# A change to a kernel

A Trainium2 kernel in raw Bass. Each change is traced through the code before it is run; then its result is given, and at the end why.

## The inputs

From the reference program:

~~~python
D_MODEL = 2048
BATCH = 1
SEQ = 512
DEPTH = 1
DEC_BATCH = 8
DEC_SEQ = 4
PAST_LEN = 4096
PAGE_SIZE = 128
MIX_WIDTH = D_MODEL
GROUP_WIDTH = MIX_WIDTH // 4
HEAD_DIM = 128
N_HEADS_GRP = GROUP_WIDTH // HEAD_DIM
CHUNK_A = 128
POOL_WINDOWS = (2, 4, 8, 16)
POOL_STATE = max(POOL_WINDOWS) - 1
MLSTM_CHUNK = 64
CONV_W = 3
D_FF = ((8 * D_MODEL // 3) + 127) // 128 * 128
N_MEM = 256
MEM_HEADS = 4
MEM_HEAD_DIM = 128
MEM_WIDTH = MEM_HEADS * MEM_HEAD_DIM
N_IN = 10 * GROUP_WIDTH + 2 * N_HEADS_GRP
EPS = 1e-6
kernel_name = 'hybrid_headgroup_decoder_step'
~~~

The reference program's inputs, by name, type and shape:

~~~text
x_prompt: float32 [1, 512, 2048]
x_sample: float32 [8, 4, 2048]
mem_prompt: float32 [1, 256, 2048]
state_pool: float32 [1, 8, 15, 512]
state_conv: float32 [1, 8, 2, 512]
state_mlstm_c: float32 [1, 8, 4, 128, 128]
state_mlstm_n: float32 [1, 8, 4, 128]
state_mlstm_m: float32 [1, 8, 4]
state_ffn_conv: float32 [1, 8, 2, 11008]
cache_mem_k: float32 [1, 8, 256, 4, 128]
cache_mem_v: float32 [1, 8, 256, 4, 128]
norm_mix: float32 [1, 2048]
w_in: float32 [1, 2048, 5128]
w_s: float32 [1, 4, 128, 128]
b_s: float32 [1, 4, 128]
w_pool: float32 [1, 4, 128, 128]
pool_scale: float32 [1, 512]
b_gate: float32 [1, 8]
mlstm_norm: float32 [1, 512]
w_dconv: float32 [1, 3, 512]
w_out: float32 [1, 2048, 2048]
mem_norm: float32 [1, 2048]
w_kv: float32 [1, 2048, 1024]
norm_cross: float32 [1, 2048]
w_q: float32 [1, 2048, 512]
w_o: float32 [1, 512, 2048]
norm_ffn: float32 [1, 2048]
w_up: float32 [1, 2048, 11008]
w_fconv: float32 [1, 3, 11008]
w_down: float32 [1, 5504, 2048]
final_norm: float32 [2048]
~~~

## The kernel

This version passes the check below. Parts that the changes do not touch are left out, as marked.

~~~python
from contextlib import ExitStack
import numpy as np
import concourse.bass as bass
from concourse import mybir
F32 = mybir.dt.float32
F32R = mybir.dt.float32r
ALU = mybir.AluOpType
ACT = mybir.ActivationFunctionType
AX = mybir.AxisListType
P = 128
D = 2048
KD = D // P
SEQ = 512
NB, NT = 8, 4
NS = NB * NT
T = SEQ + NS
TH = T // 2
H = 4
GW = H * P
NM = 256
MT = NM // P
DFF = 5504
JF = DFF // P
CH = SEQ // P
PST = 15
EPS = 1e-6
SCALE = float(P) ** -0.5
UB = 8
RING = 4
GRP = 8
NG = JF // GRP
REST = JF - NG * GRP
U_MEM, O_MEM = 0, 0
U_GATE, O_GATE = U_MEM + 2 * 8, O_MEM + 8
U_PRE, O_PRE = U_GATE + 2, O_GATE + 1
U_MIX, O_MIX = U_PRE + 2 * 2 * H, O_PRE + 2 * H
MIXERS = "CDAB"
FREE_LO = KD - 2 * H
PAN = 8
U_OUT, O_OUT = U_MIX + 2 * PAN * H, O_MIX + PAN * H
U_Q, O_Q = U_OUT + 2 * KD, O_OUT + KD
U_O, O_O = U_Q + 2 * H, O_Q + H
U_FFN, O_FFN = U_O + KD // 2, O_O + KD
FU, FO = 2 * 2 * GRP + KD, 2 * GRP + KD
U_LAST, O_LAST = U_FFN + NG * FU, O_FFN + NG * FO
U_LDN, O_LDN = U_LAST + 4 * REST, O_LAST + 2 * REST
LDN_UNITS = KD // 2
N_UNITS = U_LDN + LDN_UNITS
Y_PARTS = [[(k, k + 4) for k in range(0, KD, 4)], [(0, 2), (2, 6), (6, 10), (10, 14), (14, 16)]]
ROOT_AT, NORM_AT = 1, 3
WARM_FIRST, WARM_LAST = 9, 12
C_ID, C_ONE, C_TRI = 0, P, 2 * P
C_STRI = 3 * P
C_BLK = C_STRI + NS
C_PF = C_BLK + NB
C_PW = C_PF + 4 * H
C_INV = C_PW + H
C_EPS = C_INV + (PST + 1) * H
N_CST = C_EPS + 2
V_MEM, V_MIX, V_CROSS, V_FFN, V_FIN = [KD * n for n in range(5)]
V_BG = 5 * KD
V_PS = V_BG + 1
V_MN = V_PS + H
V_DC = V_MN + H
N_VEC = V_DC + 3 * H
EP = PST + SEQ
ES = PST + NT
PEXT = EP + NB * ES
CP = 2 + SEQ
CS = 2 + NT
CEXT = CP + NB * CS
CV = CEXT - 2
class Index:
    def __init__(self, const, reg=None, step=0):
        self.const, self.reg, self.step = const, reg, step
    def __add__(self, k):
        return Index(self.const + k, self.reg, self.step)
    def __sub__(self, k):
        return self + (-k)
    def value(self):
        return self.const if self.reg is None else self.reg * self.step + self.const
    def mod(self, m):
        assert self.step % m == 0
        return self.const % m
    def over(self, m):
        assert self.step % m == 0
        return Index(self.const // m, self.reg, self.step // m)
    def times(self, m):
        return Index(self.const * m, self.reg, self.step * m)
class Chain:
    def __init__(self, eng, sem):
        self.eng, self.sem, self.at = eng, sem, Index(0)
    def __call__(self, ins):
        ins.then_inc(self.sem, 1)
        self.at = self.at + 1
        self.eng.wait_ge(self.sem, self.at.value())
    def enter(self, reg, per, first=0):
        self.start, self.per = self.at.const, per
        self.at = Index(self.at.const - first * per, reg, per)
    def leave(self, times, first=0):
        used = self.at.const - (self.start - first * self.per)
        assert used == self.per, f"links in a round: {used}, not {self.per}"
        self.at = Index(self.start + times * self.per)
class Place:
    def __init__(self, at, spans):
        self.at, self.spans = at, [list(s) for s in spans]
    def take(self, name, shape, dt=F32):
        n = -(-int(np.prod(shape[1:])) * 4 // 32) * 32
        for s in self.spans:
            if s[1] - s[0] >= n:
                s[0] += n
                return self.at(name, s[0] - n, shape, dt)
        raise ValueError(f"no room for {name}")
def build(nc, ins, outs):
    ctx = ExitStack()
    with ctx:
        def sem(name):
            return ctx.enter_context(nc.semaphore(name))
        base = -(-nc.sbuf_base // 64) * 64
        def at(name, offset, shape, dt=F32):
            return nc.alloc_sbuf_tensor_at(name, shape, dt, offset=base + offset)
        ACT_B, UNIT_B = KD * T * 4, UB * P * 4
        R_X = 0
        R_AH = R_X + ACT_B
        R_AL = R_AH + ACT_B
        R_Y = R_AL + ACT_B
        R_RAW = R_Y + ACT_B
        R_WH = R_RAW + RING * UNIT_B
        R_WL = R_WH + RING * UNIT_B
        R_CST = R_WL + RING * UNIT_B
        R_VEC = R_CST + -(-N_CST * 4 // 32) * 32
        R_RSTD = R_VEC + -(-N_VEC * 4 // 32) * 32
        R_SQA = R_RSTD + T * 4
        R_MKV = R_SQA + T * 4
        R_FREE = R_MKV + 2 * H * NM * 4
        R_END = (nc.sbuf_usable_end - base) // 32 * 32
        R_SQT = R_END - 2 * T * 4
        x_t = at("x_t", R_X, [P, KD, T])
        a_hi = at("a_hi", R_AH, [P, KD, T], F32R)
        a_lo = at("a_lo", R_AL, [P, KD, T], F32R)
        m_raw = at("m_raw", R_AL, [P, KD, NM])
        y_t = at("y_t", R_Y, [P, KD, T])
        m_hi = at("m_hi", R_Y, [P, KD, NM], F32R)
        m_lo = at("m_lo", R_Y + KD * NM * 4, [P, KD, NM], F32R)
        kc_t = at("kc_t", R_Y, [P, H, NB, NM])
        h_hi = at("h_hi", R_Y, [P, GRP, T], F32R)
        h_lo = at("h_lo", R_Y + GRP * T * 4, [P, GRP, T], F32R)
# ... lines 148 to 150 left out
        w_hi = at("w_hi", R_WH, [P, RING, UB * P], F32R)
        w_lo = at("w_lo", R_WL, [P, RING, UB * P], F32R)
        cst = at("cst", R_CST, [P, N_CST])
        vec = at("vec", R_VEC, [P, N_VEC])
        rstd = at("rstd", R_RSTD, [P, T])
        sq_sum = at("sq_sum", R_SQA, [P, T])
        mk_t = at("mk_t", R_MKV, [P, H, NM])
        mv_t = at("mv_t", R_MKV + H * NM * 4, [P, MT, GW])
        sq_tmp = at("sq_tmp", R_SQT, [P, 2, T])
        vt_mem = at("vt_mem", R_FREE, [P, H, NM])
        rstd_m = rstd[:, 0:NM]
# ... lines 162 to 203 left out
        R_O = R_AL + FREE_LO * T * 4
# ... lines 205 to 213 left out
        R_PAD = [R_SQA, R_RAW - 2 * NB * NS * 4]
# ... lines 215 to 226 left out
        ps_out = ctx.enter_context(nc.psum_tensor("ps_out", [P, 4, 512], F32))
        ps_a = ctx.enter_context(nc.psum_tensor("ps_a", [P, 2, 512], F32))
        ps_b = ctx.enter_context(nc.psum_tensor("ps_b", [P, 2, 512], F32))
        b4, b5, b6, b7 = ps_a[:, 0, :], ps_a[:, 1, :], ps_b[:, 0, :], ps_b[:, 1, :]
# ... lines 231 to 235 left out
        landed = [sem(f"landed{n}") for n in range(RING)]
        hi_ready = sem("hi_ready")
        lo_ready = sem("lo_ready")
        half_used = sem("half_used")
        evacuated = sem("evacuated")
        cst_in = sem("cst_in")
        mem_in = [sem(f"mem_in{n}") for n in range(4)]
        x_in = [sem(f"x_in{n}") for n in range(4)]
        x_back = [sem(f"x_back{n}") for n in range(4)]
        act_hi = sem("act_hi")
        act_lo = sem("act_lo")
        sq_done = sem("sq_done")
        sq_added = sem("sq_added")
        ssq = sem("ssq")
        root = sem("root")
# ... lines 251 to 329 left out
        y_out = sem("y_out")
        stored = sem("stored")
        dve_order = sem("dve_order")
        wall, x_d = ins["wall"], ins["x"]
        scratch = nc.dram_tensor("gate_rows", (H, 3, T), F32, kind="Internal").ap()
        K_MEM, K_MIX, K_Y, K_CROSS, K_FFN = [KD * n for n in range(5)]
        S_MEM, S_MIX, S_CROSS, S_FFN, S_FIN = range(5)
        def y_at(mixer, h):
            return h * 4 + MIXERS.index(mixer)
        def halves(ap):
            return ap.rearrange("p (a b) -> p a b", a=2)
        def out_view(o):
            q = o.mod(2)
            return ps_out[:, 2 * q:2 * q + 2, 0:TH]
        def out_bank(o, n):
            return ps_out[:, 2 * o.mod(2) + n, :]
        def split_place(n):
            if n.reg is None and n.const >= U_LDN + RING:
                return l_hi[:, n.const - U_LDN - RING, :], l_lo[:, n.const - U_LDN - RING, :]
            return w_hi[:, n.mod(RING), :], w_lo[:, n.mod(RING), :]
        def last_bank(i):
            return ps_out[:, (2 * (O_LDN % 2) + i) % 4, 0:TH]
        def half(ap, n):
            return ap[:, n * TH:(n + 1) * TH]
        def smp(ap, before):
            return ap[:, before + SEQ:before + SEQ + NB * (before + NT)].rearrange("p (b t) -> p b t", t=before + NT)
        def by_smp(ap):
            return ap.rearrange("p (b t) -> p b t", t=NT)
        def eps(n=P):
            return cst[0:n, C_EPS:C_EPS + 1]
        block = ctx.enter_context(nc.Block())
        @block.sync
        def _(sp):
            def unit(n):
                sp.dma_start(w_raw[:, n, :], wall[n]).then_inc(landed[n], 16)
            def memory(n):
                sp.dma_start(m_raw[:, 4 * n:4 * n + 4, :], ins["mem"][:, 4 * n:4 * n + 4, :]).then_inc(mem_in[n], 16)
            unit(0)
            sp.dma_start(cst[:, :], ins["cst"]).then_inc(cst_in, 16)
            sp.dma_start(vec[:, :], ins["vec"]).then_inc(cst_in, 16)
            memory(0)
            memory(1)
            unit(1)
            memory(2)
            memory(3)
            unit(2)
            unit(3)
            for n in range(RING, 3 * RING):
                sp.wait_ge(lo_ready, n - RING + 1)
                sp.dma_start(w_raw[:, n % RING, :], wall[n]).then_inc(landed[n % RING], 16)
                if n % 2:
                    m = n // 2 - RING // 2
                    sp.dma_start(x_t[:, 4 * m:4 * m + 4, :], x_d[:, 4 * m:4 * m + 4, :]).then_inc(x_in[m], 16)
            with sp.Fori(3, N_UNITS // RING) as i:
                for j in range(RING):
                    sp.wait_ge(lo_ready, i * RING + (j - RING + 1))
                    sp.dma_start(w_raw[:, j, :], wall[i * RING + j]).then_inc(landed[j], 16)
            for n in range(N_UNITS // RING * RING, N_UNITS):
                sp.wait_ge(lo_ready, n - RING + 1)
                sp.dma_start(w_raw[:, n % RING, :], wall[n]).then_inc(landed[n % RING], 16)
            n_out = 0
            for n in range(2):
                for k, end in Y_PARTS[n]:
                    sp.wait_ge(y_done, n * KD + end)
                    sp.dma_start(outs["y"][:, k:end, n * TH:(n + 1) * TH], x_t[:, k:end, n * TH:(n + 1) * TH])\
                        .then_inc(y_out, 16)
# ... lines 396 to 398 left out
        def _(pool):
            n_stored = [0]
            def store(dst, src):
                pool.dma_start(dst, src).then_inc(stored, 16)
                n_stored[0] += 16
            def squares(group, n):
                if group:
                    pool.wait_ge(ssq, group)
                for k in range(KD):
                    c = group * KD + k
                    pool.wait_ge(sq_done, c + 1)
                    if k == 0:
                        nc.gpsimd.tensor_copy(sq_sum[:, 0:n], sq_tmp[:, c % 2, 0:n]).then_inc(sq_added, 1)
                    else:
                        pool.wait_ge(sq_added, c)
                        nc.gpsimd.tensor_tensor(sq_sum[:, 0:n], sq_sum[:, 0:n], sq_tmp[:, c % 2, 0:n],
                                                ALU.add).then_inc(sq_added, 1)
            squares(S_MEM, NM)
            squares(S_MIX, T)
            pool.wait_ge(evacuated, O_MEM + H)
            store(outs["mem_k"], mk_t[:, :, :])
            pool.wait_ge(mv_ready, MT)
            store(outs["mem_v"], mv_t[:, :, :])
            pool.wait_ge(act_lo, K_Y)
            pool.wait_ge(act_hi, K_Y)
            pool.wait_ge(rstd_ready, S_MIX + 1)
            pool.dma_start(ms_in[:, :], ins["m_smp"]).then_inc(smp_in, 16)
            pool.wait_ge(g_exps, 3)
            pool.dma_start(scratch, r3[:, :, :]).then_inc(rows_out, 16)
            pool.dma_start(outs["m_all"], w_row[:, :]).then_inc(rows_out, 16)
            pool.wait_ge(rows_out, 32)
            pool.wait_ge(g_cols, 2)
            pool.dma_start(n_smp[:, :, :], ins["n_smp"]).then_inc(smp_in, 16)
            def head_loads(h, i):
                pool.dma_start(rows[:, :, :], scratch[h].partition_broadcast(P)).then_inc(rows_in, 16)
                pool.dma_start(c_smp[:, :, :], ins["c_smp"][h]).then_inc(c_in, 16)
                pool.dma_start(bs_t[:, :], ins["b_s"][h].partition_broadcast(P)).then_inc(a_in, 16)
                pool.dma_start(ws_t[:, :], ins["w_s"][h]).then_inc(a_in, 16)
                pool.dma_start(wd_t[:, :], ins["w_s_smp"][h]).then_inc(a_in, 16)
# ... lines 438 to 507 left out
        def _(act):
            def split_hi(n):
                s = n.mod(RING)
                act.wait_ge(landed[s], (n.over(RING) + 1).times(16).value())
                if n.reg is None and n.const >= U_LDN + RING:
                    act.wait_ge(half_used, 2 * U_LDN)
                elif n.reg is not None or n.const >= RING:
                    act.wait_ge(half_used, (n - (RING - 1)).times(2).value())
                nc.scalar.activation(split_place(n)[0], w_raw[:, s, :], ACT.Copy).then_inc(hi_ready, 1)
            def splits(u, n=2):
                for k in range(n):
                    if u.reg is not None or u.const + 2 + k < N_UNITS:
                        split_hi(u + 2 + k)
            def square(c, src, n=T):
                if c >= 2:
                    act.wait_ge(sq_added, c - 1)
                nc.scalar.activation(sq_tmp[:, c % 2, 0:n], src, ACT.Square).then_inc(sq_done, 1)
            def rms_root(group, dst, n=T):
                act.wait_ge(ssq, group + 1)
                nc.scalar.activation(halves(dst), ps_b[:, :, 0:n // 2], ACT.Sqrt, bias=eps(),
                                     scale=1.0 / D).then_inc(root, 1)
            def act_chunks(u, src, dst, gain=None, before={}):
                for k in range(KD):
                    if k in before:
                        before[k]()
                    if k % 4 == 0:
                        act.wait_ge(half_used, 2 * (u - 2) + 1 + k // 4)
                    scale = 1.0 if gain is None else vec[:, gain + k:gain + k + 1]
                    nc.scalar.activation(dst[:, k, :], src[:, k, :], ACT.Copy, scale=scale).then_inc(act_hi, 1)
                    if k % 8 == 7:
                        split_hi(Index(u + 2 + k // 8))
            split_hi(Index(0))
            act.wait_ge(cst_in, 32)
            for k in range(KD):
                if k % 4 == 0:
                    act.wait_ge(mem_in[k // 4], 16)
                nc.scalar.activation(m_hi[:, k, :], m_raw[:, k, :], ACT.Copy,
                                     scale=vec[:, V_MEM + k:V_MEM + k + 1]).then_inc(act_hi, 1)
                square(k, m_raw[:, k, :], NM)
                if k == 7:
                    split_hi(Index(1))
            split_hi(Index(2))
            split_hi(Index(3))
            done = 0
            for o in range(1, 8):
                splits(Index(U_MEM + 2 * o))
                if o == 1:
                    rms_root(S_MEM, rstd_m, NM)
                for k in range(done, min(done + 3, KD) if o > 1 else 0):
                    if k % 4 == 0:
                        act.wait_ge(x_in[k // 4], 16)
                    nc.scalar.activation(a_hi[:, k, :], x_t[:, k, :], ACT.Copy,
                                         scale=vec[:, V_MIX + k:V_MIX + k + 1]).then_inc(act_hi, 1)
                    square(S_MIX * KD + k, x_t[:, k, :])
                    done = k + 1
            splits(Index(U_GATE))
            act.wait_ge(mv_tr, 1)
            for m in range(MT):
                nc.scalar.activation(mv_t[:, m, :], ps_a[:, m, :], ACT.Copy).then_inc(mv_ready, 1)
            rms_root(S_MIX, rstd[:, :])
            def o_or_u(j):
                act.wait_ge(evacuated, O_PRE + j + 1)
                if j < H:
                    y = y_t[:, y_at("C", j), :]
                    nc.scalar.activation(y, y, ACT.Sigmoid).then_inc(o_gate, 1)
                else:
                    y = y_t[:, y_at("A", j - H), :]
                    nc.scalar.activation(y, y, ACT.Gelu_apprx_tanh).then_inc(u_act, 1)
            splits(Index(U_PRE))
            act.wait_ge(f_ready, 1)
            nc.scalar.activation(m_row[:, :], f_row[:, :], ACT.Exp).then_inc(f_exp, 1)
            act.wait_ge(f_exp1, 1)
            nc.scalar.activation(w_row[:, :], m_row[:, :], ACT.Ln).then_inc(f_log, 1)
            for j in range(1, 5):
                splits(Index(U_PRE + 2 * j))
                o_or_u(j - 1)
            act.wait_ge(g_rows, 1)
            nc.scalar.activation(r3[:, 1, :], r3[:, 1, :], ACT.Exp, scale=-1.0).then_inc(g_exps, 1)
            nc.scalar.activation(r3[:, 2, :], w_row[:, :], ACT.Exp, scale=-1.0).then_inc(g_exps, 1)
            nc.scalar.activation(b_row[:, :], b_row[:, :], ACT.Exp).then_inc(g_exps, 1)
            for j in range(5, 8):
# ... lines 589 to 598 left out
                def slot(j):
                    splits(Index(U_MIX + 2 * j, h, 2 * PAN))
# ... lines 601 to 632 left out
            def square_x(first, group, m):
                act.wait_ge(evacuated, (m + (first + 1)).value())
                c = m + group * KD
                act.wait_ge(sq_added, (c - 1).value())
                nc.scalar.activation(sq_tmp[:, c.mod(2), :], x_t[:, m.value(), :], ACT.Square).then_inc(sq_done, 1)
# ... lines 638 to 652 left out
            def exps(i):
                act.wait_ge(topped, i + 1)
                if i >= 2:
                    act.wait_ge(turned, i - 1)
                for h in range(H):
                    nc.scalar.activation(prob[i % 2][:, h, :], ps_score[i % 2][:, h // 2, h % 2 * NM:(h % 2 + 1) * NM],
                                         ACT.Exp, bias=neg_top[i % 2][:, h:h + 1], scale=SCALE,
                                         accum_out=p_sum[i % 2][:, h:h + 1]).then_inc(exped, 1)
            def exps_s():
                act.wait_ge(s_topped, 1)
                nc.scalar.activation(prob_s[:, :], ps_sscore, ACT.Exp, bias=s_neg[:, :], scale=SCALE,
                                     accum_out=s_sum[:, :]).then_inc(s_exped, 1)
# ... lines 665 to 692 left out
            def hidden(u0, j, c, first):
                if not (first and j == 0):
                    splits(u0 + 4 * j)
                if first and j == 0:
                    rms_root(S_FFN, rstd[:, :])
                act.wait_ge(g_conv, (c + 1).value())
                nc.scalar.activation(cv[0][:, 0:CEXT - 2], cv[0][:, 0:CEXT - 2], ACT.Silu).then_inc(g_silu, 1)
                splits(u0 + 4 * j + 2)
                act.wait_ge(h_prod, (c + 1).value())
                nc.scalar.activation(h_hi[:, j, 0:SEQ], cv[0][:, 0:SEQ], ACT.Copy).then_inc(h_hi_done, 1)
                nc.scalar.activation(by_smp(h_hi[:, j, SEQ:T]), smp(cv[0], 2)[:, :, 0:NT], ACT.Copy).then_inc(h_hi_done, 1)
            def group(u0, c0, first=False):
                for j in range(GRP):
                    hidden(u0, j, c0 + j, first)
                for m in range(KD):
                    splits(u0 + 4 * GRP + m, 1)
# ... lines 709 to 713 left out
            def final_root(n):
                act.wait_ge(ssq, S_FIN + n + 1)
                nc.scalar.activation(half(rstd, n), ps_b[:, n, 0:TH], ACT.Sqrt, bias=eps(), scale=1.0 / D).then_inc(root, 1)
            def final_square(i):
                n, m = divmod(i, KD)
                act.wait_ge(evacuated, O_LDN + i + 1)
                c = (S_FIN + n) * KD + m
                act.wait_ge(sq_added, c - 1)
                nc.scalar.activation(sq_tmp[:, c % 2, 0:TH], half(x_t[:, m, :], n), ACT.Square).then_inc(sq_done, 1)
# ... lines 723 to 733 left out
        def _(pe):
            def ident(n=P):
                return cst[0:n, C_ID:C_ID + n]
            def ones(n=P, m=P):
                return cst[0:n, C_ONE:C_ONE + m]
# ... lines 739 to 755 left out
            def free(o):
                if o.reg is not None or o.const >= 2:
                    pe.wait_ge(evacuated, (o - 1).value())
            def output(o, u, hi, lo, n=(2, TH), wait_chunk=None, between=None):
                free(o)
                for v in range(2):
                    if v and between is not None:
                        between()
                    pairs = [(b, UB * v + b, v == 0 and b == 0, v == 1 and b == UB - 1, b % 4 == 3)
                             for b in range(UB)]
                    blocks(o, u + v, pairs, hi, lo, n, wait_chunk)
            def chunk_waits(k0):
                def wait(c):
                    pe.wait_ge(act_hi, k0 + c + 1)
                    pe.wait_ge(act_lo, k0 + c + 1)
                return wait
            def sum_squares(group, n=T):
                pe.wait_ge(sq_added, (group + 1) * KD)
                for k in range(2):
                    m = nc.tensor.matmul(ps_b[:, k, 0:n // 2], ones(), sq_sum[:, k * n // 2:(k + 1) * n // 2],
                                         start=True, stop=True)
                m.then_inc(ssq, 1)
            def keep_warm(n):
                for _ in range(n):
                    nc.tensor.matmul(b4[:, 0:P], ident(), ones(), start=True, stop=True)
            pe.wait_ge(cst_in, 32)
            keep_warm(WARM_FIRST)
            for o in range(8):
                output(Index(O_MEM + o), Index(U_MEM + 2 * o), m_hi, m_lo, (1, NM),
                       chunk_waits(K_MEM) if o == 0 else None, (lambda: sum_squares(S_MEM, NM)) if o == 1 else None)
            output(Index(O_GATE), Index(U_GATE), a_hi, a_lo, wait_chunk=chunk_waits(K_MIX))
            pe.wait_ge(evacuated, O_MEM + 8)
            for h in range(H):
                for m in range(MT):
                    t = nc.tensor.transpose(ps_a[:, m, P * h:P * h + P], vt_mem[:, h, P * m:P * m + P], ident())
            t.then_inc(mv_tr, 1)
            pe.wait_ge(root, S_MEM + 1)
            sum_squares(S_MIX)
            def gates_by_token():
                pe.wait_ge(g_exps, 3)
                pe.wait_ge(mv_ready, MT)
                for q, row in enumerate((a_row, b_row)):
                    for c in range(CH + 1):
                        r = P if c < CH else NS
                        n = (q * (CH + 1) + c) * H
                        t = nc.tensor.transpose(b4[0:r, n:n + H], row[:, P * c:P * c + r], ident(H))
                t.then_inc(g_tr, 1)
            def head(h, i):
                def slot(j):
                    output(i.times(PAN) + (O_MIX + j), i.times(2 * PAN) + (U_MIX + 2 * j), a_hi, a_lo)
# ... lines 806 to 808 left out
                slot(3)
                pe.wait_ge(evacuated, (i.times(PAN) + O_MIX + 3).value())
                for c in range(CH):
                    nc.tensor.transpose(b4[:, P * c:P * c + P], qkv[:, 1, P * c:P * c + P], ident())
# ... lines 813 to 861 left out
                nc.tensor.matmul(b5[:, 0:NS], va_tok[0:NS, CH, :], wd_t[:, :], start=True, stop=True)
                pe.wait_ge(h_root, (i + 1).times(2).value())
                pe.wait_ge(pooled, (i + 1).value())
                pe.wait_ge(wp_in, (i + 1).times(16).value())
                nc.tensor.matmul(b6[:, 0:TH], wp_t[:, :], y_t[:, y_at("B", h), 0:TH], start=True, stop=True)
                nc.tensor.matmul(b7[:, 0:TH], wp_t[:, :], y_t[:, y_at("B", h), TH:T], start=True, stop=True).then_inc(mixed, 1)
            for j in range(2 * H):
                output(Index(O_PRE + j), Index(U_PRE + 2 * j), a_hi, a_lo)
                if j == 6:
                    gates_by_token()
            with pe.Fori(0, H) as h:
                head(h, Index(0, h, 1))
            output(Index(O_OUT), Index(U_OUT), a_hi, a_lo, wait_chunk=chunk_waits(K_Y))
            output(Index(O_OUT + 1), Index(U_OUT + 2), a_hi, a_lo)
            with pe.Fori(1, KD // 2) as m:
                for j in range(2):
                    output(Index(O_OUT + j, m, 2), Index(U_OUT + 2 * j, m, 4), a_hi, a_lo)
            output(Index(O_Q), Index(U_Q), a_hi, a_lo, wait_chunk=chunk_waits(K_CROSS))
            pe.wait_ge(a_done, H)
            pe.wait_ge(b_done, H)
            sum_squares(S_CROSS)
            for m in range(1, H):
                output(Index(O_Q + m), Index(U_Q + 2 * m), a_hi, a_lo)
            pe.wait_ge(evacuated, O_Q + H - 1)
            def scores(i):
                bank = ps_score[i % 2]
                if i >= 2:
                    pe.wait_ge(exped, H * (i - 1))
                for h in range(H):
                    if i == 0 and h == H - 1:
                        pe.wait_ge(evacuated, O_Q + H)
                    m = nc.tensor.matmul(bank[:, h // 2, h % 2 * NM:(h % 2 + 1) * NM], q_t[:, h, P * i:P * i + P],
                                         mk_t[:, h, :], start=True, stop=True)
                m.then_inc(scored, 1)
            def scores_s():
                pe.wait_ge(pad_ready, 1)
                pe.wait_ge(kc_in, 16)
                for b in range(NB):
                    for h in range(H):
                        m = nc.tensor.matmul(ps_sscore[NS * h:NS * h + NS, :], q_pad[h // 2][:, h % 2, NS * b:NS * b + NS],
                                             kc_t[:, h, b, :], start=b == 0, stop=b == NB - 1)
                m.then_inc(s_scored, 1)
            def turn_s():
                pe.wait_ge(s_normed, 1)
                for m in range(MT):
                    t = nc.tensor.transpose(ps_sturn[:, P * m:P * m + P], prob_s[:, P * m:P * m + P], ident())
                t.then_inc(s_turned, 1)
            def value_s():
                pe.wait_ge(s_padded, 1)
                pe.wait_ge(vc_in, 16)
                for b in range(NB):
                    for m in range(MT):
                        for h in range(H):
                            v = nc.tensor.matmul(ps_svalue[NS * h:NS * h + NS, :],
                                                 p_pad[:, m * H + h, NS * b:NS * b + NS], vc_t[:, b, m, P * h:P * h + P],
                                                 start=b == 0 and m == 0, stop=b == NB - 1 and m == MT - 1)
                v.then_inc(s_attended, 1)
# ... lines 919 to 960 left out
            def hidden_waits(c0):
                def wait(c):
                    pe.wait_ge(h_hi_done, (c0 + c + 1).times(2).value())
                    pe.wait_ge(h_lo_done, (c0 + c + 1).times(2).value())
                return wait
            def down2(o, u, wait):
                for m in range(2):
                    free(o + m)
                    blocks(o + m, u + m, [(b, b, b == 0, False, m == 0 and b == 3) for b in range(GRP - 1)],
                           h_hi, h_lo, (2, TH), wait if m == 0 else None)
                for m in range(2):
                    blocks(o + m, u + m, [(GRP - 1, GRP - 1, False, True, True)], h_hi, h_lo, (2, TH),
                           wait if m == 0 else None, late=m == 1)
            def group(u0, o0, c0, first=0):
                for j in range(first, 2 * GRP):
                    output(o0 + j, u0 + 2 * j, a_hi, a_lo)
                down2(o0 + 2 * GRP, u0 + 4 * GRP, hidden_waits(c0))
                for m in range(2, KD):
                    free(o0 + 2 * GRP + m)
                    blocks(o0 + 2 * GRP + m, u0 + 4 * GRP + m, [(b, b, b == 0, b == GRP - 1, b % 4 == 3) for b in range(GRP)],
                           h_hi, h_lo, (2, TH))
# ... lines 982 to 1004 left out
            def final_sum(n):
                pe.wait_ge(sq_added, (S_FIN + n + 1) * KD)
                nc.tensor.matmul(ps_b[:, n, 0:TH], ones(), half(sq_sum, n), start=True, stop=True).then_inc(ssq, 1)
# ... lines 1008 to 1020 left out
        def _(dve):
# ... lines 1022 to 1024 left out
            def splits(u, n=2):
                for k in range(2, n + 2):
                    if u.reg is None and u.const + k >= N_UNITS:
                        continue
                    s = (u + k).mod(RING)
                    dve.wait_ge(hi_ready, (u + k + 1).value())
                    hi, lo = split_place(u + k)
                    tt(lo, w_raw[:, s, :], hi, ALU.subtract).then_inc(lo_ready, 1)
            def chunk_lo(count, dst, src, hi, gain=None):
                dve.wait_ge(act_hi, count + 1)
                if gain is None:
                    tt(dst, src, hi, ALU.subtract).then_inc(act_lo, 1)
                else:
                    stt(dst, src, vec[:, gain:gain + 1], hi, ALU.mult, ALU.subtract).then_inc(act_lo, 1)
            def inv_root(group, r):
                dve.wait_ge(root, group + 1)
                nc.vector.reciprocal(r, r).then_inc(rstd_ready, 1)
                dve.wait_ge(rstd_ready, group + 1)
            def summed(u):
                dve.wait_ge(half_used, (u + 1).times(2).value())
            def evac(o, u, dst):
                summed(u)
                tt(halves(dst), out_view(o), halves(rstd[:, :]), ALU.mult).then_inc(evacuated, 1)
            def evac_ext(o, u, dst, before):
                summed(u)
                tt(dst[:, before:before + TH], out_bank(o, 0)[:, 0:TH], rstd[:, 0:TH], ALU.mult)
                tt(dst[:, before + TH:before + SEQ], out_bank(o, 1)[:, 0:SEQ - TH], rstd[:, TH:SEQ], ALU.mult)
                tt(smp(dst, before)[:, :, before:before + NT], by_smp(out_bank(o, 1)[:, SEQ - TH:TH]),
                   by_smp(rstd[:, SEQ:T]), ALU.mult).then_inc(evacuated, 1)
                dve.wait_ge(evacuated, (o + 1).value())
            def add_to_x(o, m):
                tt(halves(x_t[:, m, :]), out_view(o), halves(x_t[:, m, :]), ALU.add).then_inc(evacuated, 1)
            def conv3(dst, src, taps):
                n = CEXT - 2
                link(ts(dst[:, 0:n], src[:, 0:n], taps(0), None, ALU.mult))
                link(stt(dst[:, 0:n], src[:, 1:n + 1], taps(1), dst[:, 0:n], ALU.mult, ALU.add))
                return stt(dst[:, 0:n], src[:, 2:n + 2], taps(2), dst[:, 0:n], ALU.mult, ALU.add)
            splits(Index(-2), 1)
            dve.wait_ge(cst_in, 32)
            for k in range(KD):
                chunk_lo(K_MEM + k, m_lo[:, k, :], m_raw[:, k, :], m_hi[:, k, :], V_MEM + k)
                if k == 7:
                    splits(Index(-1), 1)
            splits(Index(0))
            dve.wait_ge(sq_done, KD)
            def mem_out(o):
                summed(Index(U_MEM + 2 * o + 1))
                dst = mk_t[:, o, :] if o < H else vt_mem[:, o - H, :]
                tt(dst, out_bank(Index(o), 0)[:, 0:NM], rstd_m, ALU.mult).then_inc(evacuated, 1)
            done = 0
            for o in range(8):
                u = U_MEM + 2 * o
                if o:
                    splits(Index(u))
                    for k in range(done, min(done + 3, KD) if o > 1 else 0):
                        chunk_lo(K_MIX + k, a_lo[:, k, :], x_t[:, k, :], a_hi[:, k, :], V_MIX + k)
                        done = k + 1
                if o == 1:
                    inv_root(S_MEM, rstd_m)
                    mem_out(0)
                if o:
                    mem_out(o)
            def scan(bufs, pad, shifts, op):
                a, b = bufs
                for s in shifts:
                    n = a.shape[2]
                    link(tt(b[:, :, pad:n], a[:, :, pad:n], a[:, :, pad - s:n - s], op))
                    a, b = b, a
                return a[:, :, pad:n]
            def by_chunk(row):
                return row.rearrange("p (c t) -> p c t", t=P)
            SHIFTS_P, SHIFTS_S = [1 << n for n in range(7)], [1, 2]
            def gates_1():
                dve.wait_ge(mv_ready, MT)
                for b in scan_p:
                    nc.vector.memset(b[:, :, 0:P // 2], 0.0)
                for b in scan_s:
                    nc.vector.memset(b[:, :, 0:2], 0.0)
                dve.wait_ge(evacuated, O_GATE + 1)
                link(ts(gate[:, :], gate[:, :], vec[:, V_BG:V_BG + 1], None, ALU.add))
                link(copy(b_row[:, :], gate[32:32 + H, :]))
                stt(f_row[:, :], b_row[:, :], -1.0, b_row[:, :], ALU.mult, ALU.min).then_inc(f_ready, 1)
                dve.wait_ge(f_exp, 1)
                ts(m_row[:, :], m_row[:, :], 1.0, None, ALU.add).then_inc(f_exp1, 1)
            def gates_2():
                dve.wait_ge(f_log, 1)
                lp, ls = scan_p[0][:, :, P // 2:], scan_s[0][:, :, 2:]
                stt(lp, by_chunk(b_row[:, 0:SEQ]), 0.0, by_chunk(w_row[:, 0:SEQ]), ALU.min, ALU.subtract)
                link(stt(ls, by_smp(b_row[:, SEQ:T]), 0.0, by_smp(w_row[:, SEQ:T]), ALU.min, ALU.subtract))
                bp = scan(scan_p, P // 2, SHIFTS_P, ALU.add)
                bs = scan(scan_s, 2, SHIFTS_S, ALU.add)
                copy(by_chunk(b_row[:, 0:SEQ]), bp)
                link(copy(by_smp(b_row[:, SEQ:T]), bs))
                link(tt(a_row[:, :], gate[0:H, :], b_row[:, :], ALU.subtract))
            def gates_3():
# ... lines 1120 to 1134 left out
                link(tt(by_smp(m_row[:, SEQ:T]), top_s, ms_in[:, :].unsqueeze(2).broadcast_to([H, NB, NT]), ALU.max))
            def gates_4():
                m_p, m_s = by_chunk(m_row[:, 0:SEQ]), by_smp(m_row[:, SEQ:T])
                ts(r3[:, 0, :], m_row[:, :], -1.0, None, ALU.mult)
                tt(by_chunk(r3[:, 1, 0:SEQ]), m_p, m_prev[:, :].unsqueeze(2).broadcast_to([H, CH, P]), ALU.subtract)
                tt(by_smp(r3[:, 1, SEQ:T]), m_s, ms_in[:, :].unsqueeze(2).broadcast_to([H, NB, NT]), ALU.subtract)
                link(tt(w_row[:, :], b_row[:, :], m_row[:, :], ALU.add))
                tt(by_chunk(b_row[:, 0:SEQ]), by_chunk(a_row[:, 0:SEQ]), m_p[:, :, P - 1:P].broadcast_to([H, CH, P]),
                   ALU.subtract)
                tt(by_smp(b_row[:, SEQ:T]), by_smp(a_row[:, SEQ:T]), m_s[:, :, NT - 1:NT].broadcast_to([H, NB, NT]),
                   ALU.subtract).then_inc(g_rows, 1)
            splits(Index(U_GATE))
            inv_root(S_MIX, rstd[:, :])
            evac(Index(O_GATE), Index(U_GATE + 1), gate[:, :])
            steps = [gates_2, gates_3, gates_4]
            splits(Index(U_PRE))
            gates_1()
            for j in range(2 * H):
                if j:
                    splits(Index(U_PRE + 2 * j))
                evac(Index(O_PRE + j), Index(U_PRE + 2 * j + 1), y_t[:, y_at("C", j) if j < H else y_at("A", j - H), :])
                if j < len(steps):
# ... lines 1157 to 1160 left out
            def mix_lo(k):
                chunk_lo(K_Y + k, a_lo[:, k, :], y_t[:, k, :], a_hi[:, k, :])
            def head(h, i, last=False):
                def o_(j):
                    return i.times(PAN) + (O_MIX + j)
                def u_(j):
                    return i.times(2 * PAN) + (U_MIX + 2 * j)
                def col(t, n):
                    return t[:, bass.ds(h + n, 1)]
# ... lines 1170 to 1297 left out
            LINKS = 25
# ... lines 1299 to 1306 left out
            def out_proj(j, split=True):
                if split:
                    splits(j.times(2) + U_OUT)
                summed(j.times(2) + (U_OUT + 1))
                add_to_x(j + O_OUT, j.value())
# ... lines 1312 to 1333 left out
            def tops(i):
                dve.wait_ge(scored, i + 1)
                link(nc.vector.tensor_reduce(top[i % 2][:, :], ps_score[i % 2].rearrange("p a (h m) -> p (a h) m", m=NM),
                                             AX.X, ALU.max))
                ts(neg_top[i % 2][:, :], top[i % 2][:, :], -SCALE, None, ALU.mult).then_inc(topped, 1)
            def over_sum(i):
                dve.wait_ge(exped, H * (i + 1))
                link(nc.vector.reciprocal(p_inv[i % 2][:, :], p_sum[i % 2][:, :]))
                tt(prob[i % 2][:, :, :], prob[i % 2][:, :, :], p_inv[i % 2][:, :].unsqueeze(2).broadcast_to([P, H, NM]),
                   ALU.mult).then_inc(normed, 1)
# ... lines 1344 to 1382 left out
            def ffn_lo(k):
                chunk_lo(K_FFN + k, a_lo[:, k, :], x_t[:, k, :], a_hi[:, k, :], V_FFN + k)
# ... lines 1385 to 1420 left out
            def group(u0, o0, c0, first=False):
                for j in range(GRP):
                    hidden(u0, o0, j, c0 + j, first)
                for m in range(KD):
                    splits(u0 + (4 * GRP + m), 1)
                    summed(u0 + (4 * GRP + m))
                    add_to_x(o0 + (2 * GRP + m), m)
# ... lines 1428 to 1434 left out
            def final_scale(n):
                dve.wait_ge(root, S_FIN + n + 1)
                nc.vector.reciprocal(half(rstd, n), half(rstd, n)).then_inc(rstd_ready, 1)
                dve.wait_ge(rstd_ready, S_FIN + n + 1)
            def final_norm(n, k):
                y = half(x_t[:, k, :], n)
                stt(y, y, vec[:, V_FIN + k:V_FIN + k + 1], half(rstd, n), ALU.mult, ALU.mult).then_inc(y_done, 1)
# ... lines 1442 to 1459 left out
    def cols(w, a):
        return w[:, a:a + P]
    def panel(w):
        k = w.shape[0] // P
        return w.reshape(k // UB, UB, P, P).transpose(0, 2, 1, 3).reshape(k // UB, P, UB * P)
    w_in, w_up, w_down, w_o = i["w_in"][0], i["w_up"][0], i["w_down"][0], i["w_o"][0]
    out = np.zeros((N_UNITS, P, UB * P), np.float32)
    at = 0
    def put(units):
        nonlocal at
        out[at:at + units.shape[0], :, 0:units.shape[2]] = units
        at += units.shape[0]
# ... lines 1472 to 1523 left out
def by_feature(v):
    v = v.reshape(v.shape[:-1] + (v.shape[-1] // P, P))
    return np.ascontiguousarray(np.moveaxis(np.moveaxis(v, -1, 0), -1, 1))
def vectors(i):
    v = np.zeros((P, N_VEC), np.float32)
    for at, name in ((V_MEM, "mem_norm"), (V_MIX, "norm_mix"), (V_CROSS, "norm_cross"), (V_FFN, "norm_ffn")):
        v[:, at:at + KD] = by_feature(i[name][0])
    v[:, V_FIN:V_FIN + KD] = by_feature(i["final_norm"])
    v[0:H, V_BG] = i["b_gate"][0, 0:H]
    v[32:32 + H, V_BG] = i["b_gate"][0, H:2 * H]
    v[:, V_PS:V_PS + H] = by_feature(i["pool_scale"][0])
    v[:, V_MN:V_MN + H] = by_feature(i["mlstm_norm"][0])
    v[:, V_DC:V_DC + 3 * H] = by_feature(i["w_dconv"][0]).reshape(P, 3 * H)
    return v
def laid_out(i):
# ... lines 1539 to 1551 left out
    return {
# ... lines 1553 to 1560 left out
        "b_s": np.concatenate([np.tile(b_s, (1, CH)), np.tile(b_s[:, 0:NT], (1, NB))], axis=1),
# ... lines 1562 to 1571 left out
OUTPUTS = {
# ... lines 1573 to 1577 left out
def kernel(**inputs):
# ... lines 1579 to 1581 left out
    arrays, ins, outs = {}, {}, {}
    nc = bacc.Bacc("TRN2", target_bir_lowering=False, num_devices=1)
    for name, a in laid_out(i).items():
        arrays["in_" + name] = a = np.ascontiguousarray(a)
        ins[name] = nc.dram_tensor("in_" + name, a.shape, mybir.dt.from_np(a.dtype), kind="ExternalInput").ap()
    for name, shape in OUTPUTS.items():
        outs[name] = nc.dram_tensor("out_" + name, shape, F32, kind="ExternalOutput").ap()
# ... lines 1589 to 1607 left out
~~~

## The check

Each version is built for the chip and then run in the instruction-level simulator with its race detector on. The run must end, and the outputs must be finite and agree with the reference within bounds. A version can fail by a data race, a semaphore race, a deadlock, NaN or inf, wrong values, a read of memory that it has not written, or a refusal by the build. The simulator fills memory that was never written with NaN and refuses most reads of bytes that still belong to an earlier tile. The race detector takes semaphore waits and drains, with what follows from them, as order. Queue order serves between TensorE's matmuls and transposes, except in the row-tile case below; on another engine it does not order a compute instruction's write after an earlier compute instruction's read, whatever the distance. It also counts as data races, when nothing orders them, two engines on one PSUM bank and 32-partition quadrant, reads included; two matmuls from different row tiles of one tiling mode into one bank and quadrant; and two Pool instructions in which different Q7 cores both read or both write the same 16 partitions, the cores being counted from each operand's start partition. A wait on an engine's compute instruction covers its earlier compute instructions. Most reads of SBUF or PSUM bytes last written under another tensor's name are refused, padding included.

## Change 1, to the kernel above

~~~diff
--- before.py
+++ after.py
@@ -138,7 +138,8 @@
         x_t = at("x_t", R_X, [P, KD, T])
         a_hi = at("a_hi", R_AH, [P, KD, T], F32R)
         a_lo = at("a_lo", R_AL, [P, KD, T], F32R)
-        m_raw = at("m_raw", R_AL, [P, KD, NM])
+        m_raw = at("m_raw", R_AL + ACT_B - KD * NM * 4, [P, KD, NM])
+        m_sq = at("m_sq", R_AH + ACT_B - KD * NM * 4, [P, KD, NM])
         y_t = at("y_t", R_Y, [P, KD, T])
         m_hi = at("m_hi", R_Y, [P, KD, NM], F32R)
         m_lo = at("m_lo", R_Y + KD * NM * 4, [P, KD, NM], F32R)
@@ -239,6 +240,8 @@
         half_used = sem("half_used")
         evacuated = sem("evacuated")
         cst_in = sem("cst_in")
+        vec_in = sem("vec_in")
+        warm_in = sem("warm_in")
         mem_in = [sem(f"mem_in{n}") for n in range(4)]
         x_in = [sem(f"x_in{n}") for n in range(4)]
         x_back = [sem(f"x_back{n}") for n in range(4)]
@@ -343,6 +346,8 @@
             return ps_out[:, 2 * q:2 * q + 2, 0:TH]
         def out_bank(o, n):
             return ps_out[:, 2 * o.mod(2) + n, :]
+        def memory_bank(o):
+            return ps_out[:, o % 4, 0:NM]
         def split_place(n):
             if n.reg is None and n.const >= U_LDN + RING:
                 return l_hi[:, n.const - U_LDN - RING, :], l_lo[:, n.const - U_LDN - RING, :]
@@ -365,13 +370,13 @@
             def memory(n):
                 sp.dma_start(m_raw[:, 4 * n:4 * n + 4, :], ins["mem"][:, 4 * n:4 * n + 4, :]).then_inc(mem_in[n], 16)
             unit(0)
-            sp.dma_start(cst[:, :], ins["cst"]).then_inc(cst_in, 16)
-            sp.dma_start(vec[:, :], ins["vec"]).then_inc(cst_in, 16)
+            sp.dma_start(vec[:, :], ins["vec"]).then_inc(vec_in, 16)
             memory(0)
             memory(1)
+            memory(2)
             unit(1)
-            memory(2)
             memory(3)
+            sp.dma_start(cst[:, :], ins["cst"]).then_inc(cst_in, 16)
             unit(2)
             unit(3)
             for n in range(RING, 3 * RING):
@@ -413,8 +418,6 @@
                         pool.wait_ge(sq_added, c)
                         nc.gpsimd.tensor_tensor(sq_sum[:, 0:n], sq_sum[:, 0:n], sq_tmp[:, c % 2, 0:n],
                                                 ALU.add).then_inc(sq_added, 1)
-            squares(S_MEM, NM)
-            squares(S_MIX, T)
             pool.wait_ge(evacuated, O_MEM + H)
             store(outs["mem_k"], mk_t[:, :, :])
             pool.wait_ge(mv_ready, MT)
@@ -524,7 +527,8 @@
                 nc.scalar.activation(sq_tmp[:, c % 2, 0:n], src, ACT.Square).then_inc(sq_done, 1)
             def rms_root(group, dst, n=T):
                 act.wait_ge(ssq, group + 1)
-                nc.scalar.activation(halves(dst), ps_b[:, :, 0:n // 2], ACT.Sqrt, bias=eps(),
+                src = ps_b[:, 0, 0:n] if group == S_MEM else ps_b[:, :, 0:n // 2]
+                nc.scalar.activation(dst if group == S_MEM else halves(dst), src, ACT.Sqrt, bias=eps(),
                                      scale=1.0 / D).then_inc(root, 1)
             def act_chunks(u, src, dst, gain=None, before={}):
                 for k in range(KD):
@@ -537,13 +541,12 @@
                     if k % 8 == 7:
                         split_hi(Index(u + 2 + k // 8))
             split_hi(Index(0))
-            act.wait_ge(cst_in, 32)
+            act.wait_ge(vec_in, 16)
             for k in range(KD):
                 if k % 4 == 0:
                     act.wait_ge(mem_in[k // 4], 16)
                 nc.scalar.activation(m_hi[:, k, :], m_raw[:, k, :], ACT.Copy,
                                      scale=vec[:, V_MEM + k:V_MEM + k + 1]).then_inc(act_hi, 1)
-                square(k, m_raw[:, k, :], NM)
                 if k == 7:
                     split_hi(Index(1))
             split_hi(Index(2))
@@ -551,20 +554,26 @@
             done = 0
             for o in range(1, 8):
                 splits(Index(U_MEM + 2 * o))
-                if o == 1:
+                if o <= 2:
+                    for k in range((o - 1) * KD // 2, o * KD // 2):
+                        nc.scalar.activation(m_sq[:, k, :], m_raw[:, k, :], ACT.Square).then_inc(sq_done, 1)
+                if o == 3:
+                    act.wait_ge(cst_in, 16)
                     rms_root(S_MEM, rstd_m, NM)
                 for k in range(done, min(done + 3, KD) if o > 1 else 0):
                     if k % 4 == 0:
                         act.wait_ge(x_in[k // 4], 16)
                     nc.scalar.activation(a_hi[:, k, :], x_t[:, k, :], ACT.Copy,
                                          scale=vec[:, V_MIX + k:V_MIX + k + 1]).then_inc(act_hi, 1)
-                    square(S_MIX * KD + k, x_t[:, k, :])
                     done = k + 1
+            for k in range(KD // 2):
+                square(S_MIX * KD + k, x_t[:, k, :])
             splits(Index(U_GATE))
+            for k in range(KD // 2, KD):
+                square(S_MIX * KD + k, x_t[:, k, :])
             act.wait_ge(mv_tr, 1)
             for m in range(MT):
                 nc.scalar.activation(mv_t[:, m, :], ps_a[:, m, :], ACT.Copy).then_inc(mv_ready, 1)
-            rms_root(S_MIX, rstd[:, :])
             def o_or_u(j):
                 act.wait_ge(evacuated, O_PRE + j + 1)
                 if j < H:
@@ -574,6 +583,7 @@
                     y = y_t[:, y_at("A", j - H), :]
                     nc.scalar.activation(y, y, ACT.Gelu_apprx_tanh).then_inc(u_act, 1)
             splits(Index(U_PRE))
+            rms_root(S_MIX, rstd[:, :])
             act.wait_ge(f_ready, 1)
             nc.scalar.activation(m_row[:, :], f_row[:, :], ACT.Exp).then_inc(f_exp, 1)
             act.wait_ge(f_exp1, 1)
@@ -778,19 +788,46 @@
             def keep_warm(n):
                 for _ in range(n):
                     nc.tensor.matmul(b4[:, 0:P], ident(), ones(), start=True, stop=True)
-            pe.wait_ge(cst_in, 32)
-            keep_warm(WARM_FIRST)
-            for o in range(8):
-                output(Index(O_MEM + o), Index(U_MEM + 2 * o), m_hi, m_lo, (1, NM),
-                       chunk_waits(K_MEM) if o == 0 else None, (lambda: sum_squares(S_MEM, NM)) if o == 1 else None)
+            def memory_output(o, wait_chunk=None, between=None):
+                if o >= 4:
+                    pe.wait_ge(evacuated, o - 3)
+                for v in range(2):
+                    if v and between is not None:
+                        between()
+                    u = U_MEM + 2 * o + v
+                    pe.wait_ge(hi_ready, u + 1)
+                    pe.wait_ge(lo_ready, u + 1)
+                    for b in range(UB):
+                        c = UB * v + b
+                        if wait_chunk is not None:
+                            wait_chunk(c)
+                        wh, wl = w_hi[:, u % RING, P * b:P * b + P], w_lo[:, u % RING, P * b:P * b + P]
+                        nc.tensor.matmul(memory_bank(o), wh, m_hi[:, c, :], start=c == 0, stop=False)
+                        nc.tensor.matmul(memory_bank(o), wh, m_lo[:, c, :], start=False, stop=False)
+                        m = nc.tensor.matmul(memory_bank(o), wl, m_hi[:, c, :], start=False, stop=c == KD - 1)
+                        if b % 4 == 3:
+                            m.then_inc(half_used, 1)
+            def memory_squares(first):
+                for k in range(first, first + KD // 2):
+                    pe.wait_ge(sq_done, k + 1)
+                    m = nc.tensor.matmul(ps_b[:, 0, 0:NM], ones(), m_sq[:, k, :], start=k == 0, stop=k == KD - 1)
+                    m.then_inc(sq_added, 1)
+            pe.wait_ge(warm_in, 1)
+            for _ in range(WARM_FIRST):
+                nc.tensor.matmul(b4[:, 0:P], sq_tmp[:, 0, 0:P], sq_tmp[:, 0, P:2 * P], start=True, stop=True)
+            memory_output(0, chunk_waits(K_MEM))
+            memory_output(1)
+            pe.wait_ge(cst_in, 16)
+            memory_output(2, between=lambda: memory_squares(0))
+            memory_output(3, between=lambda: memory_squares(KD // 2))
+            for o in range(4, 8):
+                memory_output(o)
             output(Index(O_GATE), Index(U_GATE), a_hi, a_lo, wait_chunk=chunk_waits(K_MIX))
             pe.wait_ge(evacuated, O_MEM + 8)
             for h in range(H):
                 for m in range(MT):
                     t = nc.tensor.transpose(ps_a[:, m, P * h:P * h + P], vt_mem[:, h, P * m:P * m + P], ident())
             t.then_inc(mv_tr, 1)
-            pe.wait_ge(root, S_MEM + 1)
-            sum_squares(S_MIX)
             def gates_by_token():
                 pe.wait_ge(g_exps, 3)
                 pe.wait_ge(mv_ready, MT)
@@ -865,8 +902,11 @@
                 pe.wait_ge(wp_in, (i + 1).times(16).value())
                 nc.tensor.matmul(b6[:, 0:TH], wp_t[:, :], y_t[:, y_at("B", h), 0:TH], start=True, stop=True)
                 nc.tensor.matmul(b7[:, 0:TH], wp_t[:, :], y_t[:, y_at("B", h), TH:T], start=True, stop=True).then_inc(mixed, 1)
+            def token_squares():
+                pe.wait_ge(root, S_MEM + 1)
+                sum_squares(S_MIX)
             for j in range(2 * H):
-                output(Index(O_PRE + j), Index(U_PRE + 2 * j), a_hi, a_lo)
+                output(Index(O_PRE + j), Index(U_PRE + 2 * j), a_hi, a_lo, between=token_squares if j == 0 else None)
                 if j == 6:
                     gates_by_token()
             with pe.Fori(0, H) as h:
@@ -1059,31 +1099,44 @@
                 link(ts(dst[:, 0:n], src[:, 0:n], taps(0), None, ALU.mult))
                 link(stt(dst[:, 0:n], src[:, 1:n + 1], taps(1), dst[:, 0:n], ALU.mult, ALU.add))
                 return stt(dst[:, 0:n], src[:, 2:n + 2], taps(2), dst[:, 0:n], ALU.mult, ALU.add)
+            nc.vector.memset(sq_tmp[:, 0, 0:2 * P], 0.0).then_inc(warm_in, 1)
             splits(Index(-2), 1)
-            dve.wait_ge(cst_in, 32)
+            dve.wait_ge(vec_in, 16)
             for k in range(KD):
                 chunk_lo(K_MEM + k, m_lo[:, k, :], m_raw[:, k, :], m_hi[:, k, :], V_MEM + k)
                 if k == 7:
                     splits(Index(-1), 1)
             splits(Index(0))
-            dve.wait_ge(sq_done, KD)
             def mem_out(o):
                 summed(Index(U_MEM + 2 * o + 1))
                 dst = mk_t[:, o, :] if o < H else vt_mem[:, o - H, :]
-                tt(dst, out_bank(Index(o), 0)[:, 0:NM], rstd_m, ALU.mult).then_inc(evacuated, 1)
+                tt(dst, memory_bank(o), rstd_m, ALU.mult).then_inc(evacuated, 1)
             done = 0
             for o in range(8):
                 u = U_MEM + 2 * o
                 if o:
                     splits(Index(u))
+                    if o == 4:
+                        dve.wait_ge(sq_done, KD)
                     for k in range(done, min(done + 3, KD) if o > 1 else 0):
                         chunk_lo(K_MIX + k, a_lo[:, k, :], x_t[:, k, :], a_hi[:, k, :], V_MIX + k)
                         done = k + 1
-                if o == 1:
+                if o == 3:
                     inv_root(S_MEM, rstd_m)
-                    mem_out(0)
-                if o:
+                    for e in range(3):
+                        mem_out(e)
+                if o >= 3:
                     mem_out(o)
+            def token_square(k):
+                c = S_MIX * KD + k
+                dve.wait_ge(sq_done, c + 1)
+                if k == 0:
+                    copy(sq_sum[:, :], sq_tmp[:, c % 2, :]).then_inc(sq_added, 1)
+                else:
+                    dve.wait_ge(sq_added, c)
+                    tt(sq_sum[:, :], sq_sum[:, :], sq_tmp[:, c % 2, :], ALU.add).then_inc(sq_added, 1)
+            for k in range(KD // 2):
+                token_square(k)
             def scan(bufs, pad, shifts, op):
                 a, b = bufs
                 for s in shifts:
@@ -1144,10 +1197,12 @@
                 tt(by_smp(b_row[:, SEQ:T]), by_smp(a_row[:, SEQ:T]), m_s[:, :, NT - 1:NT].broadcast_to([H, NB, NT]),
                    ALU.subtract).then_inc(g_rows, 1)
             splits(Index(U_GATE))
+            for k in range(KD // 2, KD):
+                token_square(k)
+            steps = [gates_2, gates_3, gates_4]
+            splits(Index(U_PRE))
             inv_root(S_MIX, rstd[:, :])
             evac(Index(O_GATE), Index(U_GATE + 1), gate[:, :])
-            steps = [gates_2, gates_3, gates_4]
-            splits(Index(U_PRE))
             gates_1()
             for j in range(2 * H):
                 if j:
~~~

### Trace

1. The diff in order.
   - `m_raw` moves to the end of the a_lo area, and `m_sq` is new at the end of the a_hi area.
   - New semaphores `vec_in` and `warm_in`; `cst_in` now counts 16.
   - `memory_bank(o)` gives one of the four `ps_out` banks per memory output.
   - SP: `vec` loads early and `cst` late.
   - Pool: both `squares` calls leave.
   - ACT: `rms_root` gets a one-bank form for S_MEM; `square(k, m_raw…)` becomes Square into `m_sq` at o = 1, 2; the S_MEM root moves to o = 3; token squares move after the o loop; the S_MIX root moves after `splits(Index(U_PRE))`.
   - PE: a warm-up on `sq_tmp`, `memory_output`, `memory_squares` into `ps_b` bank 0, and `token_squares` between the halves of the first O_PRE output.
   - DVE: memset of `sq_tmp`, `mem_out` delayed to o = 3, `token_square` adding into `sq_sum`, and `inv_root(S_MIX)` later.

2. Places. ACT_B = 16·544·4 = 34816 bytes and KD·NM·4 = 16384, so `m_raw` covers bytes 18432 to 34816 of the a_lo area and `m_sq` the same span of a_hi. A chunk of a_hi or a_lo has 2176 bytes. Chunks 0..2 end at 6528, clear of both; chunk 8 (17408 to 19584) is the first to overlap. ACT writes a_hi chunk 8 at o = 4 (6..8), after the S_MEM root. PE has read `m_sq` by then: the splits at o = 4 wait `half_used` 16, which PE raises after its last memory square.

3. Warm-up. DVE runs `nc.vector.memset(sq_tmp[:, 0, 0:2 * P], 0.0).then_inc(warm_in, 1)` and PE runs `pe.wait_ge(warm_in, 1)` before reading columns 0..255 of `sq_tmp` slot 0. The bytes are written under the same name first and ordered by the wait. The moving and stationary operands are SBUF and the output is PSUM bank b4, so the operands are legal.

4. First memory outputs. `memory_output(0)` waits `hi_ready` 1 and `lo_ready` 1, and per chunk `act_hi`, `act_lo`. ACT converts after `vec_in` 16 and `mem_in[k // 4]` 16; DVE follows `act_hi`. Is `cst` read before it lands? PE waits `cst_in` 16 ahead of `memory_output(2, …)`, where `ones()` is first used, and ACT waits the same before `eps()`. Both reads are covered. Outputs 0..3 go to `ps_out` banks 0..3, so no bank is reused before output 4, which has `pe.wait_ge(evacuated, o - 3)`, that is 1.

5. The weight ring through this part. ACT at o = 1 splits units 4, 5, needing `half_used` 2 and 4, so units 0 and 1 are used; that is `memory_output(0)`. It then writes `m_sq` chunks 0..7, giving `sq_done` 8. At o = 2 it splits units 6, 7, needing `half_used` 6 and 8 (`memory_output(1)` done), then writes chunks 8..15, giving `sq_done` 16, then a_hi chunks 0..2, giving `act_hi` 19. At o = 3 it splits units 8, 9, needing `half_used` 10 and 12, met when units 4 and 5 are used by `memory_output(2)`. Between those units PE runs `memory_squares(0)` with `sq_done` 1..8, all available. `memory_output(3)` uses units 6, 7 and `memory_squares(8)` with `sq_done` 9..16. Everything up to here proceeds.

6. The S_MEM root. ACT at o = 3 runs `act.wait_ge(cst_in, 16)` and then `rms_root(S_MEM, rstd_m, NM)`, whose first line is still `act.wait_ge(ssq, group + 1)`, here `ssq` >= 1. Who raises `ssq` to 1? In the earlier code `sum_squares(S_MEM, NM)` did, through `m.then_inc(ssq, 1)`. That call is gone. Its replacement is `memory_squares`, whose only increment is `m.then_inc(sq_added, 1)`: sixteen matmuls give `sq_added` 16 and leave `ssq` at 0.

7. Could another increment of `ssq` come first? On PE the next one is `sum_squares(S_MIX)`, now inside `token_squares`, which begins with `pe.wait_ge(root, S_MEM + 1)`. `root` 1 comes only from the very `rms_root` that is waiting. `sum_squares(S_CROSS)` and `final_sum` lie far later in PE's program. Pool's `squares` only waits on `ssq`. The hidden `blocks` lines between `ones` and `free` are not called by `memory_output`, which is fully printed, so nothing unseen stands on PE's path up to this point.

8. Does PE even reach `token_squares`? After `memory_output(3)` comes `memory_output(4)`, which waits `evacuated` >= 1. The first `evacuated` increment is DVE's `mem_out(0)`. DVE at o = 3 splits units 8, 9, then meets `chunk_lo(K_MIX + 3, …)`, which waits `act_hi` 20. ACT stopped at 19, because its chunks 3..5 follow the root. Past that, DVE would meet `inv_root(S_MEM, rstd_m)`, waiting `root` 1. So DVE halts before `mem_out(0)`.

9. The state at the stop: ACT holds at `ssq` 1 with the value 0; DVE at `act_hi` 20 with 19; PE at `evacuated` 1 with 0; Pool at `evacuated` O_MEM + H = 4 with 0. SP soon runs out of `lo_ready`: units 0..9 are split, so it can load through unit 13 at most in the fixed loop and Fori, then waits as well. No engine has an independent path that raises any of these semaphores. The cycle is ACT on PE, PE on DVE, DVE on ACT.

10. Anything that fails before the stop? `ps_b` bank 0 is touched by PE alone up to this point, and `ps_out` also, since neither ACT nor DVE has read them. `b4` likewise. Chunks 0..2 of a_lo, written by DVE at o = 2, are disjoint from `m_raw`. ACT's writes of `m_sq` are fresh bytes, and PE reads each chunk k only after `sq_done` k + 1. The Trainium skill's page on PSUM says the first matmul of an accumulation group must clear the written bits, and `start=k == 0` does so; bank 0 of `ps_b` holds no other open group, and each memory output has its own bank. No race or unwritten read shows.

11. The rest, briefly. For the token squares the `sq_added` count would continue from 16: `square` at c = 16 waits 15, and `token_square(0)` raises it to 17. That numbering agrees, and `sum_squares(S_MIX)` waits 32. These lines are not reached. Operand legality at build: Square writes SBUF, DVE reads one PSUM input in `mem_out`, and `m_sq` adds no space beyond the existing a_hi area, so no refusal shows.

12. Weighing. The one fault found is certain on every schedule: the memory reduction no longer announces itself on `ssq`, while the root still waits there, and the only later increments stand behind that root. It precedes the first use of the reused a_hi and a_lo chunks, and nothing printed fails ahead of it. The forecast is a hang, with ACT stopped at `ssq` >= 1.

Verdict before the run: it deadlocks (chance of passing: 2 in 100).

### Result

The version deadlocked.

~~~text
DeadlockException: Deadlock detected!
simulate(): machine quiescent with 13 timeline(s) still parked — deadlock:
  Core 0: DVE waits for ACT, ACT waits for PE, PE waits for DVE.
  The program has branches, so an instruction said to be still to come may never run.
  Core 0: DVE is stuck at I-12147 (TensorScalarPtr, kernel.py:1078): act_hi (Sem123) is 19 and must be >= 20. ACT I-692 (Activation, kernel.py:566) would add 1, but comes 1 instruction after I-691, where ACT is stuck; 60 more instructions would add to it.
  Core 0: ACT is stuck at I-691 (Activation, kernel.py:531): ssq (Sem127) is 0 and must be >= 1. PE I-2689 (Matmult, kernel.py:785) would add 1, but comes 373 instructions after I-2283, wh
~~~

## Trying a fix

Steps 6 to 9 found this: ACT I-691 is stuck at `ssq` 0 of 1, DVE at `act_hi` 19 of 20. A repair must raise `ssq` after the last memory square, while `sq_added` still totals 16 and each matmul keeps one increment. The message is cut inside ACT's line.

~~~diff
--- before.py
+++ after.py
@@ -812,8 +812,9 @@
                     pe.wait_ge(sq_done, k + 1)
                     m = nc.tensor.matmul(ps_b[:, 0, 0:NM], ones(), m_sq[:, k, :], start=k == 0, stop=k == KD - 1)
-                    m.then_inc(sq_added, 1)
+                    m.then_inc(ssq if k == KD - 1 else sq_added, 1)
             pe.wait_ge(warm_in, 1)
             for _ in range(WARM_FIRST):
-                nc.tensor.matmul(b4[:, 0:P], sq_tmp[:, 0, 0:P], sq_tmp[:, 0, P:2 * P], start=True, stop=True)
+                m = nc.tensor.matmul(b4[:, 0:P], sq_tmp[:, 0, 0:P], sq_tmp[:, 0, P:2 * P], start=True, stop=True)
+            m.then_inc(sq_added, 1)
             memory_output(0, chunk_waits(K_MEM))
             memory_output(1)
~~~

The last memory matmul now gives `ssq` 1, so the root runs and chunk 3 of a_hi follows. The last warm-up matmul plus fifteen squares give `sq_added` 16, so `token_square(1)` still meets its 17 and `sum_squares(S_MIX)` its 32. The early count frees no live bytes, because the first `square` follows the root. The remaining risk is a fault in the later token squares or left-out lines that the stop hid; the printed waits there trace cleanly. Chance of passing: 85 in 100.

The patched version passed the check.

The run confirms that the root now gets its `ssq` count and that the stop hid no second fault that the check can see; the patched version was not run on a chip. The patch cures the fault and gives up no part of the change, though `sq_added` reaches 16 one memory square early. "A repair must" overstates: no printed line requires one increment per matmul, and the total of 16 is needed only while the token counts start there. Nor must a repair raise `ssq`: the S_MEM root could wait for `sq_added` 16 instead, if every later wait on `ssq` were lowered by one. No other printed place needs mending.

## Why change 1 failed

A wait needs an increment that can be reached without passing that same wait. Before the change `sum_squares(S_MEM, NM)`, between the halves of output 1, supplied it ahead of everything that depends on the root. A chip would stall on the same wait, since the Trainium skill's page on debugging hangs lists unsatisfiable semaphore waits; not run.

The trace in hindsight. The forecast was right, by the true cause. Step 6 decided it by asking who raises `ssq`, and steps 7 to 9 closed the other ways out; these steps hold.

Step 7 set the left-out `blocks` aside soundly, because `memory_output` is printed in full. Step 11's lines were not reached in the failing run. The patched version keeps the `m_raw` and `m_sq` placement, the warm-up matmuls, the late `cst` and the token adds on DVE. It reaches the token squares and passes, in line with step 11's numbering from 16.

To carry over. When a reduction is rewritten and its old helper call removed, list every semaphore that the helper raised and find, for each wait that stays, an increment that does not itself stand behind that wait.
